# A change to a kernel

A Trainium2 kernel in raw Bass. Each change is traced through the code before it is run; then its result is given, and at the end why.

## The inputs

From the reference program:

~~~python
D_MODEL = 1024
BATCH = 1
SEQ = 256
DEPTH = 2
HEAD_DIM = 64
ROPE_THETA = 10000.0
NORM_EPS = 1e-6
Q_BLOCK = 128
D_FF = 2816
A_HEADS = 4
IDX_HEADS = 4
IDX_DIM = 64
DSA_TOPK_MAX = 256
B_HEADS = 4
MOBA_BLOCK = 256
MOBA_TOPK = 3
C_HEADS = 8
C_GROUPS = 2
C_REP = C_HEADS // C_GROUPS
CMP_BLOCK = 32
CMP_STRIDE = 16
CMP_HIDDEN = 128
SLC_BLOCK = 64
SLC_TOPN = 16
WINDOW = 512
FORCE_SCORE = 1e30
N_BRANCH = 3
A_WIDTH = A_HEADS * HEAD_DIM
B_WIDTH = B_HEADS * HEAD_DIM
C_WIDTH = C_HEADS * HEAD_DIM
IN_SIZES = (A_WIDTH, 2 * HEAD_DIM, IDX_HEADS * IDX_DIM, IDX_DIM, IDX_HEADS, 3 * B_WIDTH, C_WIDTH, 6 * C_GROUPS * HEAD_DIM, 3 * C_HEADS, N_BRANCH * D_MODEL)
IN_COLS = sum(IN_SIZES)
kernel_name = 'hybrid_dsa_moba_nsa_macaron'
_drawn_inputs = setup_inputs
def setup_inputs(seed: int = 0) -> dict:
    key = jax.random.key(seed)
    k = jax.random.split(key, 22)
    L, D = DEPTH, D_MODEL
    def nrm(kk, shape, fan_in):
        return jax.random.normal(kk, shape, jnp.float32) * (fan_in ** -0.5)
    def gain(kk, shape):
        return 1.0 + 0.05 * jax.random.normal(kk, shape, jnp.float32)
    cmp_in = CMP_BLOCK * HEAD_DIM
    return {
        'x': jax.random.normal(k[0], (BATCH, SEQ, D), jnp.float32),
        'ffn1_norm': gain(k[1], (L, D)),
        'ffn1_w_gate': nrm(k[2], (L, D, D_FF), D),
        'ffn1_w_up': nrm(k[3], (L, D, D_FF), D),
        'ffn1_w_down': nrm(k[4], (L, D_FF, D), D_FF),
        'mix_norm': gain(k[5], (L, D)),
        'w_in': nrm(k[6], (L, D, IN_COLS), D),
        'cmp_pos_k': 0.1 * jax.random.normal(k[7], (L, CMP_BLOCK, HEAD_DIM), jnp.float32),
        'cmp_w1_k': nrm(k[8], (L, cmp_in, CMP_HIDDEN), cmp_in),
        'cmp_w2_k': nrm(k[9], (L, CMP_HIDDEN, HEAD_DIM), CMP_HIDDEN),
        'cmp_pos_v': 0.1 * jax.random.normal(k[10], (L, CMP_BLOCK, HEAD_DIM), jnp.float32),
        'cmp_w1_v': nrm(k[11], (L, cmp_in, CMP_HIDDEN), cmp_in),
        'cmp_w2_v': nrm(k[12], (L, CMP_HIDDEN, HEAD_DIM), CMP_HIDDEN),
        'w_branch_a': nrm(k[13], (L, A_WIDTH, D), A_WIDTH),
        'w_branch_b': nrm(k[14], (L, B_WIDTH, D), B_WIDTH),
        'w_branch_c': nrm(k[15], (L, C_WIDTH, D), C_WIDTH),
        'w_out': nrm(k[16], (L, D, D), D),
        'ffn2_norm': gain(k[17], (L, D)),
        'ffn2_w_gate': nrm(k[18], (L, D, D_FF), D),
        'ffn2_w_up': nrm(k[19], (L, D, D_FF), D),
        'ffn2_w_down': nrm(k[20], (L, D_FF, D), D_FF),
        'final_norm': gain(k[21], (D,)),
    }
def setup_inputs(seed=0):
    import zlib
    import numpy as np
    out = dict(_drawn_inputs(seed))
    spreads = {}
    factors = {'cmp_pos_k': 8.0}
    for name, (base, spread) in spreads.items():
        noise = np.random.default_rng([zlib.crc32(name.encode()), seed]).standard_normal(out[name].shape)
        drawn = base * np.exp(spread * noise) if base else spread * noise
        out[name] = jnp.asarray(drawn.astype(out[name].dtype))
    for name, factor in factors.items():
        out[name] = (out[name] * factor).astype(out[name].dtype)
    return out
~~~

## The kernel

This version passes the check below. Parts that the changes do not touch are left out, as marked.

~~~python
from contextlib import ExitStack
import numpy as np
import concourse.bass as bass
from concourse import mybir
F32 = mybir.dt.float32
F32R = mybir.dt.float32r
BF16 = mybir.dt.bfloat16
ALU = mybir.AluOpType
ACT = mybir.ActivationFunctionType
AX_X = mybir.AxisListType.X
ds = bass.ds
P = 128
SEQ, D, DFF, DEPTH = 256, 1024, 2816, 2
NT = SEQ // P
KD = D // P
HD = 64
# ... lines 17 to 28 left out
NPROJ = M_G
LASTU = NPROJ - 5 * 512
SLAB = 2048
FSTEP = 256
NSTEP = DFF // FSTEP
# ... lines 34 to 39 stand in the diff
KBLK = {"A": 0, "I": 1, "S": 2, "W": 4}
BKEYS, NTURN, NKB, NPAIR = 6, 8, 6, 3
ROPE = {
    0: [(A_Q, 4, ("first", 0)), (A_K, 1, ("pair", 0, 0))],
    1: [(I_Q, 4, ("first", 2)), (I_K, 1, ("pair", 0, 1)), (B_Q, 4, ("first", 4))],
    2: [(B_K, 4, ("first", BKEYS))],
# ... lines 46 to 62 left out
PIECE = {p[:2]: n for n, p in enumerate([p for p in FIRST if p[1] + p[2] < 4])}
# ... lines 64 to 69 left out
def build(nc, x_in, ffn1_w_gate, ffn1_w_up, ffn1_w_down, w_in, cmp_w1_k, cmp_w2_k, cmp_w1_v, cmp_w2_v,
# ... lines 71 to 73 left out
    with ctx:
        def sb(name, shape, dt=F32):
            return ctx.enter_context(nc.sbuf_tensor(name, shape, dt))
        def sem(name):
            return ctx.enter_context(nc.semaphore(name))
        raw = sb("raw", [P, 3, SLAB])
        whi = sb("whi", [P, 3, SLAB], F32R)
        wlo = sb("wlo", [P, 3, SLAB], F32R)
        x = sb("x", [P, NT, D])
        ht_hi = sb("ht_hi", [P, KD, SEQ], F32R)
        ht_lo = sb("ht_lo", [P, KD, SEQ], F32R)
        at_hi = sb("at_hi", [P, 2, SEQ], F32R)
        at_lo = sb("at_lo", [P, 2, SEQ], F32R)
        bt_hi = sb("bt_hi", [P, 2, SEQ], F32R)
        bt_lo = sb("bt_lo", [P, 2, SEQ], F32R)
        scr = sb("scr", [P, 4 * SEQ])
# ... lines 90 to 95 stand in the diff
        rs_2 = gr[:, 768:1792].rearrange("p (t b c) -> p t b c", t=NT, b=4)
        turned_1 = gr[:, 2048:4096].rearrange("p (q c) -> p q c", q=4)
        cmpm = gr[:, 3072:4096].rearrange("p (v j c) -> p v j c", v=2, j=16)
# ... lines 99 to 106 left out
        hid_rows = p_t[:, 2, 0:P]
        w1_k = sb("w1_k", [P, 1024])
        pr = sb("proj", [P, NT, NPROJ])
# ... lines 110 to 118 stand in the diff
        cos_s = sb("cos_s", [P, NT, HD])
        sin_s = sb("sin_s", [P, NT, HD])
        rtmp = prob[:, 0, 0:NT * 8 * HD].rearrange("p (t h c) -> p t h c", t=NT, h=8)
        xg = gr[:, D:3 * D].rearrange("p (m c) -> p m c", m=4)
# ... lines 123 to 131 left out
        rows = sb("rows", [112, P])
# ... lines 133 to 137 left out
        rstd = sb("rstd", [P, NT])
# ... lines 139 to 154 left out
        ps = ctx.enter_context(nc.psum_tensor("ps", [P, 8, 512], F32))
# ... lines 156 to 168 left out
        slab_used = sem("slab_used")
# ... lines 170 to 186 left out
        x_new = sem("x_new")
        xt_ps = sem("xt_ps")
        hth = sem("hth")
        htl = sem("htl")
        ssq_done = sem("ssq_done")
        rstd_ready = sem("rstd_ready")
        sub_out = sem("sub_out")
        silu_done = sem("silu_done")
# ... lines 195 to 202 stand in the diff
        fill_ps = sem("fill_ps")
        fill_a = sem("fill_a")
        crossed = [sem(f"crossed{n}") for n in range(2)]
# ... lines 206 to 243 left out
        def slot(s):
            return of(s)[1] % 3
# ... lines 246 to 248 left out
        def wait_used(eng, l, s):
            i, c = of(s)
            eng.wait_ge(slab_used, l * LAYER_SLABS + i * 3 + (c + 1 + 3))
# ... lines 252 to 294 left out
        HID_T, K_OUT, V_OUT = slice(256, 320), slice(320, 352), slice(352, 416)
        def heads_bank(n):
            return 5 if n == 3 else 7
        def heads_parts(n):
            return ((at_hi, at_lo), (bt_hi, bt_lo), (ht_hi[:, 4:6, :], ht_lo[:, 4:6, :]),
                    (ht_hi[:, 6:8, :], ht_lo[:, 6:8, :]))[n]
# ... lines 301 to 304 left out
        def by_pe(l, f, i):
            return isinstance(i, int) and l == f == i == 0
        def final(i):
            return isinstance(i, int) and i == NSTEP - 1
        def gate_slab(f, i):
# ... lines 310 to 322 stand in the diff
                eng.wait_ge(at_ps, 1)
# ... lines 324 to 354 stand in the diff
        def fill_bank(f):
            return 4 + f % 4
        def copy_fill(copy, f):
            bank = fill_bank(f)
            block, b = FILLS[f]
            if block is None:
                v = b
                for g in range(2):
                    src = ps[g * HD:(g + 1) * HD, bank, 0:SEQ]
# ... lines 364 to 373 left out
        def load_piece(eng, p, parts=(0, 1)):
            s, r0, nk = p
            v = raw[:, s, piece_cols(p)].rearrange("p (k c) -> p k c", k=nk)
            row, col = 512 * (s % 2) + r0 * P, FSTEP * (s // 2)
            done = first_in[PIECE[p[:2]]] if p[:2] in PIECE else raw_in[s]
            for j in parts:
                part = (ffn1_w_gate, ffn1_w_up)[j][ds(0, 1), ds(row, nk * P), ds(col, FSTEP)].rearrange("a (k p) c -> p (a k) c", p=P)
                eng.dma_start(v[:, :, j * FSTEP:(j + 1) * FSTEP], part).then_inc(done, 16)
# ... lines 382 to 392 left out
        def _(dve):
# ... lines 394 to 401 left out
            def convert(l, s, w=SLAB):
                wait_raw(dve, l, s)
                wait_hi(dve, l, s)
                i, c = of(s)
                wait_used(dve, l, (i, c - 3))
                n = slot(s)
                nc.vector.tensor_tensor(wlo[:, n, 0:w], raw[:, n, 0:w], whi[:, n, 0:w].bitcast(F32),
                                        ALU.subtract).then_inc(lo_done, 1)
# ... lines 410 to 419 left out
            def prep(l, n, banks, blocks=range(4), cols_of=None):
                for k in cols_of or [2 * b + j for b in blocks for j in range(2)]:
                    if l == n == k == 0:
                        dve.wait_ge(head_hi, 1)
                    elif head_block(l, n, k // 2):
                        dve.wait_ge(hth, k + 1)
                    elif k % 2 == 0:
                        dve.wait_ge(hth, (l * 3 + n) * KD + k + 2)
                    src = turned_x(l, n, k, banks)
                    nc.vector.scalar_tensor_tensor(ht_lo[:, k, :], src, gain(l, n, k),
                                                   ht_hi[:, k, :].bitcast(F32), ALU.mult,
                                                   ALU.subtract).then_inc(htl, 1)
            def residual(l, n, bank0, factor, last_slab, banks=None):
                for g in range(4):
# ... lines 434 to 442 left out
                    nc.vector.scalar_tensor_tensor(xv, ps[:, bank0 + g, :], factor, xv, ALU.mult,
                                                   ALU.add).then_inc(x_new, 1)
                if banks:
                    prep(l, n + 1, banks, [1])
            def products(l, f, i):
                r = l * 2 + f
                for t in range(NT):
                    dve.wait_ge(silu_done, r * (2 * NSTEP) + i * 2 + t + 1)
                    bank = t + step_bank(f, i)
# ... lines 452 to 474 stand in the diff
                    dve.wait_ge(head_ps, 1)
                    dve.wait_ge(setup_v, 1)
                    nc.vector.tensor_scalar(ht_hi[:, 0, :], turned_x(0, 0, 0, (2, 3)), gain(0, 0, 0), None, ALU.mult)\
# ... lines 478 to 493 left out
                products(l, f, 0)
                if l == f == 0:
                    convert(l, s0 + 3)
                else:
                    turn_product(l, f, 0)
# ... lines 499 to 523 stand in the diff
                    dve.wait_ge(tables_in, TABLE_DMAS * 16)
                dve.wait_ge(proj_done, l * 12 + 2 * u + 2)
                for c0, nh, place in ROPE[u]:
                    src = pr[:, :, c0:c0 + nh * HD].rearrange("p t (h c) -> p t h c", h=nh)
                    into, b0 = {"first": rs_1, "second": rs_2, "pair": pairs}[place[0]], place[1]
                    if nh == 1:
                        dst = into[:, :, b0:b0 + 1, place[2] * HD:place[2] * HD + HD]
                    else:
                        dst = into[:, :, b0:b0 + nh // 2, :].rearrange("p t b (e c) -> p t (b e) c", e=2)
# ... lines 533 to 843 left out
        def _(pool):
# ... lines 845 to 883 left out
            for part in x_in_sb:
                pool.wait_ge(part, 16)
            pool.sem_inc(x_new, 4)
            def norm(p):
                pool.wait_ge(ssq_done, p * NT + NT)
                apart(pool)
                nc.gpsimd.tensor_scalar(msq[:, :], ssq[:, :], 1.0 / D, EPS, ALU.mult, ALU.add).then_inc(rstd_ready, 1)
                pool.wait_ge(rstd_ready, p * 3 + 1)
                nc.gpsimd.tensor_tensor(rstd[:, :], msq[:, :], mhalf[:, :], ALU.pow).then_inc(rstd_ready, 1)
                pool.wait_ge(rstd_ready, p * 3 + 2)
                apart(pool)
                nc.gpsimd.tensor_scalar(hrstd[:, :], rstd[:, :], 0.5, None, ALU.mult).then_inc(rstd_ready, 1)
            def cross(l, n):
                wait_step(pool, l, ("turn", n))
                for a in range(4):
                    for q in range(4):
                        dst = (qk_1, qk_2)[n][32 * q:32 * q + 32, :, :, 32 * a:32 * a + 32, :]
                        src = turned[n][32 * a:32 * a + 32, q, :].rearrange("p (e c) -> p e c", e=4 * NT)
# ... lines 902 to 908 stand in the diff
                norm(l * 3 + 1)
                cross(l, 0)
# ... lines 911 to 913 left out
                for w in range(6):
                    for t in range(NT):
# ... lines 916 to 918 left out
                        nc.gpsimd.tensor_scalar(gv, gv, 0.5, 0.5, ALU.mult, ALU.add).then_inc(gate_ready, 1)
# ... lines 920 to 925 left out
        def _(eng):
            eng.dma_start(rows[:, :], rows_dram).then_inc(rows_in, 16)
            load_piece(eng, FIRST[0], (1,))
            def convert(l, s, w=SLAB):
                wait_raw(eng, l, s)
                i, c = of(s)
                wait_used(eng, l, (i, c - 3))
                n = slot(s)
                nc.scalar.activation(whi[:, n, 0:w], raw[:, n, 0:w], ACT.Copy).then_inc(hi_done, 1)
# ... lines 935 to 942 left out
            def squares(p):
                for t in range(NT):
                    nc.scalar.activation(p_t[:, t, :].bitcast(BF16), x[:, t, :], ACT.Square,
                                         accum_out=ssq[:, t:t + 1]).then_inc(ssq_done, 1)
            def prep(l, n, banks, blocks=range(4), cols_of=None):
                for k in cols_of or [2 * b + j for b in blocks for j in range(2)]:
                    if l == n == k == 0:
                        eng.sem_inc(hth, 1)
# ... lines 951 to 955 left out
                    src = turned_x(l, n, k, banks)
                    nc.scalar.activation(ht_hi[:, k, :], src, ACT.Copy,
                                         scale=gain(l, n, k)).then_inc(hth, 1)
                if n == 1 and 3 in blocks:
                    squares(l * 3 + n)
            def silu(l, f, i, first):
                r = l * 2 + f
                wait_used(eng, l, gate_slab(f, i))
                for t in range(NT):
                    if not first:
                        eng.wait_ge(act_done, r * (2 * NSTEP) + i * 2)
                    nc.scalar.activation(sg[:, t, :], ps[:, t + step_bank(f, i), 0:FSTEP], ACT.Silu,
# ... lines 968 to 976 stand in the diff
                    for m, p in enumerate(FIRST):
                        convert_piece(p)
# ... lines 979 to 989 left out
                if f == 1:
                    warm_up(ACT.Silu)
                eng.wait_ge(rstd_ready, (l * 3 + n) * 3 + 3)
                silu(l, f, 0, True)
                if l == f == 0:
                    convert(l, s0 + 3)
# ... lines 996 to 1019 stand in the diff
                wait_used(eng, l, FFN_SLABS + (2 * u + 1 if u < 5 else 12))
                for t in range(NT):
                    nc.scalar.activation(pr[:, t, u * 512:u * 512 + w], ps[:, 2 * (u % 2) + t, 0:w], ACT.Copy,
                                         scale=rstd[:, t:t + 1]).then_inc(proj_done, 1)
            def gates(l, w):
                wait_used(eng, l, FFN_SLABS + 14 + 2 * w)
                for t in range(NT):
                    nc.scalar.activation(gate[:, t, w // 2, (w % 2) * 512:(w % 2 + 1) * 512], ps[:, t, :], ACT.Tanh,
                                         scale=hrstd[:, t:t + 1]).then_inc(gate_t, 1)
            def exps(l, e, before=None):
# ... lines 1030 to 1043 left out
                if e == 2:
                    wait_step(eng, l, ("index", 1))
# ... lines 1046 to 1057 left out
            def prob_out(l, e, f):
                eng.wait_ge(pt_ps, l * PT_LAYER + fills_before(e) + f + 1)
                if PAIRS[e] == "C":
                    nc.scalar.activation(pc_t, ps[:, pt_bank(e, f), 0:SEQ], ACT.Copy).then_inc(pt_a, 1)
# ... lines 1062 to 1160 left out
        def _(pe):
# ... lines 1162 to 1165 left out
            def ready(l, s):
                wait_hi(pe, l, s)
                wait_lo(pe, l, s)
# ... lines 1169 to 1183 left out
            def by_pieces(l, s, kk, k, first, banks, wh, wl, start, stop):
# ... lines 1185 to 1197 left out
                for n in (0, 2, 1) if early else (0, 1, 2):
                    if n == 1:
                        weights(first_lo, wait_lo)
# ... lines 1201 to 1207 left out
            def wide(l, s, k0, nk, banks, width, kstart, kstop, first=False, n=0, between={}, pieces=False):
# ... lines 1209 to 1212 left out
                for kk in range(nk):
# ... lines 1214 to 1219 left out
                    if first:
                        pe.wait_ge(htl, (l * 3 + n) * KD + k + 1)
# ... lines 1222 to 1225 left out
                ins.then_inc(slab_used, 1)
            def tall(l, s, hi, lo, k0, bank0, start, stop, signal=None, between={}, bank_of=lambda g: g,
# ... lines 1228 to 1231 left out
                for g in order:
# ... lines 1233 to 1235 left out
                    for j in range(2):
                        ins = three(ps[:, bank0 + bank_of(g), :], hi[:, k0 + j, t * P:(t + 1) * P],
                                    lo[:, k0 + j, t * P:(t + 1) * P], wv[:, j, half * 512:(half + 1) * 512],
                                    wr[:, j, half * 512:(half + 1) * 512], start and j == 0, stop and j == 1)
                    if g == 3:
                        ins.then_inc(slab_used, 1)
                    elif signal is not None:
# ... lines 1243 to 1249 stand in the diff
                    b = step_bank(f, i)
# ... lines 1251 to 1256 stand in the diff
                for j in range(2):
                    for t in range(NT):
                        ins = nc.tensor.transpose(ps[:, 2, j * SEQ + t * P:j * SEQ + (t + 1) * P],
                                                  act[:, t, j * P:(j + 1) * P], ident[:, :])
                ins.then_inc(at_ps, 1)
            def down(l, f, i, s, start=False, between={}, order=range(4)):
# ... lines 1263 to 1269 stand in the diff
            def ffn(l, f):
                s0, last = f * (FFN_SLABS + MIX_SLABS), NSTEP - 1
                banks = (2, 3) if f == 0 else (4, 5)
                if f == l == 0:
                    prep(l, 0, banks, [0])
                    idle_matmuls(2)
                    gate_up(l, f, 0, True, {1: lambda: prep(0, 0, banks, [1]), 3: lambda: prep(0, 0, banks, [2, 3])})
                else:
                    gate_up(l, f, 0, True, {2: lambda: prep(l, 2 * f, banks, [2, 3])})
                wide(l, s0 + 2, 0, 4, (0, 1), 512, 0, KD - 1, pieces=l == f == 0)
                if by_pe(l, f, 0):
# ... lines 1281 to 1293 stand in the diff
                    prep(l, n, (2, 3), [1])
                else:
                    down(l, f, last, s0 + FFN_SLABS - 1, order=LAST_ORDER)
            def fill(l, f):
                bank = fill_bank(f)
                last = next((g for g in range(f - 1, -1, -1) if fill_bank(g) == bank), None)
# ... lines 1300 to 1305 left out
                for t in range(NT):
                    cols_out = slice(t * P, (t + 1) * P)
                    if block is not None:
                        src = pairs[:, t, block, :]
                    else:
                        c0 = (C_KC, C_VC)[b]
                        src = pr[:, t, c0:c0 + P]
                    ins = nc.tensor.transpose(ps[:, bank, cols_out], src, ident[:, :])
                ins.then_inc(fill_ps, 1)
            def compress(l):
                for v in range(2):
                    pe.wait_ge(w1_in[v], (l + 1) * 32)
                for j in range(8):
                    for half in range(2):
                        for v in range(2):
                            r0 = 2 * CPAD * (2 * half + v)
                            ins = nc.tensor.matmul(ps[r0:r0 + 2 * CPAD, 7, 0:P], cmpm[:, v, 8 * half + j, :],
                                                   w1[v][half][:, j, :], start=j == 0, stop=j == 7,
                                                   skip_group_check=True)
# ... lines 1325 to 1508 left out
            nc.tensor.transpose(ps[:, 0, 0:112], rows[:, :], ident[0:112, 0:112]).then_inc(setup_pe, 1)
# ... lines 1510 to 1514 left out
        def _(sp):
            def load(l, s, parts):
                i, c = of(s)
                before = c - 3
                sp.wait_ge(lo_done, l * LAYER_SLABS + i * 3 + before + 1 + 3)
                for dst, src in parts:
                    sp.dma_start(dst, src).then_inc(raw_in[slot(s)], 16)
            def rows_cols(w, l, r0, nk, c0, n):
                v = w[ds(l, 1), ds(r0, nk * P), ds(c0, n)]
                return v.rearrange("a (k p) c -> p (a k) c", p=P)
            def slab(s, nk):
                return lambda w: raw[:, slot(s), 0:nk * w].rearrange("p (k c) -> p k c", k=nk)
            def load_gate_up(l, s, wg, wu, a, col):
                v = slab(s, 4)(512)
                load(l, s, [(v[:, :, 0:FSTEP], rows_cols(wg, l, 512 * a, 4, col, FSTEP)),
                            (v[:, :, FSTEP:], rows_cols(wu, l, 512 * a, 4, col, FSTEP))])
# ... lines 1531 to 1536 left out
            def load_halves(l, s, w, r0, nk, c0, n):
                v = slab(s, nk)(n)
                h = nk // 2
                load(l, s, [(v[:, 0:h, :], rows_cols(w, l, r0, h, c0, n)),
                            (v[:, h:nk, :], rows_cols(w, l, r0 + h * P, nk - h, c0, n))])
            def ffn(l, f, wg, wu, wd):
                s0 = f * (FFN_SLABS + MIX_SLABS)
                i0 = 1
                if l == f == 0:
                    load_first()
                    load_gate_up(l, s0 + 3, wg, wu, 1, FSTEP)
                    load_halves(l, s0 + 4, wd, 0, 2, 0, D)
                    i0 = 2
                else:
# ... lines 1551 to 1571 stand in the diff
                S = FFN_SLABS
                for m in range(10):
                    load_halves(l, S + m, w_in, 512 * (m % 2), 4, 512 * (m // 2), 512)
                sp.wait_ge(ssq_done, (l * 3 + 1) * NT + NT)
                sp.wait_ge(slab_used, l * LAYER_SLABS + FFN_SLABS + 3)
                for v, a, w in ((0, 0, cmp_w1_k), (1, 0, cmp_w1_v), (1, 1, cmp_w1_v)):
                    sp.dma_start(w1[v][a], rows_cols(w, l, 8 * a * P, 8, 0, P)).then_inc(w1_in[v], 16)
                for m, k0, nk in M_LAST:
                    load_halves(l, S + m, w_in, k0 * P, nk, 5 * 512, LASTU)
                for q in range(12):
                    if q == 2:
                        sp.wait_ge(crossed[0], (l + 1) * 256)
                        sp.dma_start(w1[0][1], rows_cols(cmp_w1_k, l, 8 * P, 8, 0, P)).then_inc(w1_in[0], 16)
# ... lines 1585 to 1595 left out
            for m in (0, 1, 3):
                sp.wait_ge(scaled_out[m], 1)
                sp.dma_start(out_part(m), xg[:, m, :]).then_inc(out_done, 16)
            sp.wait_ge(out_done, 4 * 16)
# ... lines 1600 to 1623 left out
~~~

## The check

Each version is built for the chip and then run in the instruction-level simulator with its race detector on. The run must end, and the outputs must be finite and agree with the reference within bounds. A version can fail by a data race, a semaphore race, a deadlock, NaN or inf, wrong values, a read of memory that it has not written, or a refusal by the build. The simulator fills memory that was never written with NaN and refuses most reads of bytes that still belong to an earlier tile. The race detector takes semaphore waits and drains, with what follows from them, as order. Queue order serves between TensorE's matmuls and transposes, except in the row-tile case below; on another engine it does not order a compute instruction's write after an earlier compute instruction's read, whatever the distance. It also counts as data races, when nothing orders them, two engines on one PSUM bank and 32-partition quadrant, reads included; two matmuls from different row tiles of one tiling mode into one bank and quadrant; and two Pool instructions in which different Q7 cores both read or both write the same 16 partitions, the cores being counted from each operand's start partition. A wait on an engine's compute instruction covers its earlier compute instructions. Most reads of SBUF or PSUM bytes last written under another tensor's name are refused, padding included.

## Change 1, to the kernel above

~~~diff
--- before.py
+++ after.py
@@ -34,6 +34,10 @@
 FFN_SLABS = 3 * NSTEP
 MIX_SLABS = 33
 LAYER_SLABS = 2 * FFN_SLABS + MIX_SLABS
+PAIR = NSTEP - 3
+PAIR_SLAB = 3 * PAIR - 1
+OUT_SLAB = PAIR_SLAB + 6
+SUMS = ["T1", "T3", "T2", "T4"]
 M_LAST = ((10, 0, 3), (11, 3, 3), (12, 6, 2))
 M_B, M_A, M_C = 25, 26, 27
 QBLK = {"A": 0, "I": 2, "B": 4}
@@ -90,6 +94,33 @@
         sg = scr[:, 0:512].rearrange("p (t c) -> p t c", t=NT)
         act = scr[:, 512:1024].rearrange("p (t c) -> p t c", t=NT)
         kvs = scr[:, :].rearrange("p (v g c) -> p v g c", v=2, g=2)
+        with ExitStack() as ffn_only:
+            def sums(name, dt):
+                return ffn_only.enter_context(nc.sbuf_tensor(name, [P, SLAB], dt))
+            sum_hi, sum_raw = {}, {}
+            for n in reversed(SUMS):
+                sum_hi[n] = sums(f"{n}_hi", F32R)
+                sum_raw[n] = sums(f"{n}_raw", F32)
+            side_hi_all = sums("side_hi", F32R)
+            side_raw_all = sums("side_raw", F32)
+            act_blocks = ffn_only.enter_context(nc.sbuf_tensor("act_blocks", [P, 1024], F32))
+        with ExitStack() as ffn_rest:
+            def rests(name, dt):
+                return ffn_rest.enter_context(nc.sbuf_tensor(name, [P, SLAB], dt))
+            sum_lo = {}
+            for n in reversed(SUMS):
+                gated_all = rests(f"gated_{n}", F32)
+                sum_lo[n] = rests(f"{n}_lo", F32R)
+            rests("side_gap", F32)
+            side_lo_all = rests("side_lo", F32R)
+        side_hi, side_raw, side_lo = ([v[:, 512 * n:512 * n + 512].rearrange("p (k c) -> p k c", k=4) for n in range(4)]
+                                      for v in (side_hi_all, side_raw_all, side_lo_all))
+        m1_out = scr[:, 0:512]
+        m5_out, u2, v57, up_1 = (sum_raw["T1"][:, 512 * n:512 * n + 512] for n in range(4))
+        up_0, gate_1 = v57, m5_out
+        sg_2, act_2 = (gated_all[:, 1024 * n:1024 * n + 1024].rearrange("p (t c) -> p t c", t=NT) for n in range(2))
+        act_turns = [(v[:, 0:512], v[:, 512:1024]) for v in
+                     (act_blocks, sum_raw["T3"][:, 0:1024], sum_raw["T3"][:, 1024:2048])]
         gr = sb("gates", [P, NT * 3 * D])
         gate = gr[:, :].rearrange("p (b t c) -> p t b c", t=NT, b=3)
         pairs = gr[:, 0:768].rearrange("p (t b c) -> p t b c", t=NT, b=NPAIR)
@@ -110,9 +141,6 @@
         w1 = [[v.rearrange("p (j c) -> p j c", j=8) for v in halves] for halves in
               ((w1_k[:, :], gr[:, 2048:3072]),
                (w1_v[:, :], p_t[:, 0:2, :].rearrange("p f c -> p (f c)")))]
-        pr_all = pr[:, :, :].rearrange("p t c -> p (t c)")
-        act_b = pr_all[:, 4096:4608]
-        act_x = pr_all[:, 4608:5120]
         pc_t = w1_k[:, 0:SEQ]
         sc_t = w1_k[:, SEQ:2 * SEQ]
         turned = [turned_1, prob_all[:, 1024:3072].rearrange("p (q c) -> p q c", q=4)]
@@ -195,8 +223,18 @@
         act_done = sem("act_done")
         at_ps = sem("at_ps")
         act_turned = sem("act_turned")
-        act_crossed = sem("act_crossed")
-        act_crossed_rest = sem("act_crossed_rest")
+        act_crossed = [sem(f"act_crossed{n}") for n in range(3)]
+        act_crossed_rest = [sem(f"act_crossed_rest{n}") for n in range(3)]
+        part_in = [sem(f"part_in{n}") for n in range(4)]
+        side_sum = sem("side_sum")
+        side_h = sem("side_h")
+        side_l = sem("side_l")
+        sum_done = sem("sum_done")
+        sum_h = sem("sum_h")
+        sum_l = sem("sum_l")
+        pair_ps = sem("pair_ps")
+        pair_out = sem("pair_out")
+        pair_sum = sem("pair_sum")
         ath = sem("ath")
         atl = sem("atl")
         proj_done = sem("proj_done")
@@ -310,13 +348,13 @@
             s0 = f * (FFN_SLABS + MIX_SLABS)
             if not isinstance(i, int):
                 return (i, s0)
-            return s0 + (1 if i == 0 else 3 * i - 1 if final(i) else 3 * i)
+            return s0 + (1 if i == 0 else OUT_SLAB - 1 if final(i) else 3 * i)
         def step_bank(f, i):
             return (first_bank(f) if i == 0 else 2 if final(i) else 0) if isinstance(i, int) else 0
         def direct(i):
-            return isinstance(i, int) and i in (0, NSTEP - 1)
+            return isinstance(i, int) and i == 0
         def crossings(l, f, i):
-            return (l * 2 + f) * (NSTEP - 2) + i - 1
+            return l * 2 + f + 1 if n_set(i) else (l * 2 + f) * PAIR + i
         def wait_turned(eng, l, f, i):
             r = l * 2 + f
             if by_pe(l, f, i):
@@ -324,31 +362,37 @@
             elif direct(i):
                 eng.wait_ge(act_turned, r * NSTEP + i)
             else:
-                eng.wait_ge(act_crossed, (crossings(l, f, i) + 1) * (16 * len(BY_ACT)))
-                eng.wait_ge(act_crossed_rest, (crossings(l, f, i) + 1) * (16 * len(BY_POOL)))
+                eng.wait_ge(act_crossed[n_set(i)], crossings(l, f, i) * (16 * len(BY_ACT)))
+                eng.wait_ge(act_crossed_rest[n_set(i)], crossings(l, f, i) * (16 * len(BY_POOL)))
         BY_ACT = [(3, 0), (3, 1), (3, 2), (3, 3), (2, 3)]
         BY_POOL = [(a, q) for a in range(4) for q in range(4) if (a, q) not in BY_ACT]
-        def act_quarters(rows, b):
-            return act_b[rows, 128 * b:128 * b + 128], act_x[rows, 128 * b:128 * b + 128]
+        def n_set(i):
+            return i - PAIR if isinstance(i, int) and i > PAIR else 0
+        def act_set(i):
+            return act_turns[n_set(i)]
         def cross_act(eng, l, f, i, blocks, done):
             eng.wait_ge(act_turned, (l * 2 + f) * NSTEP + i)
             apart(eng)
             for a, q in blocks:
-                eng.dma_start(act_quarters(slice(32 * q, 32 * q + 32), a)[1],
-                              act_quarters(slice(32 * a, 32 * a + 32), q)[0]).then_inc(done, 16)
+                blocks_in, blocks_out = act_set(i)
+                eng.dma_start(blocks_out[32 * q:32 * q + 32, P * a:P * a + P],
+                              blocks_in[32 * a:32 * a + 32, P * q:P * q + P]).then_inc(done[n_set(i)], 16)
         def turned_product(l, f, i):
-            src = ps[:, 2, :] if by_pe(l, f, i) else act_x
             if by_pe(l, f, i):
-                return src.rearrange("p (e a c) -> p e a c", e=4, a=4)
-            return src.rearrange("p (a e c) -> p e a c", e=4, a=4)
+                return ps[:, 2, :].rearrange("p (e a c) -> p e a c", e=4, a=4)
+            return act_set(i)[1].rearrange("p (a e c) -> p e a c", e=4, a=4)
         def by_blocks(part):
             return part.rearrange("p j c -> p (j c)").rearrange("p (e a c) -> p e a c", e=4, a=4)
         def act_parts(i):
-            if isinstance(i, int) and i == NSTEP - 2:
+            if isinstance(i, int) and i == PAIR:
                 return [h[:, 0:2, :] for h in (bt_hi, bt_lo)]
             if final(i):
                 return [h[:, KD - 2:KD, :] for h in (ht_hi, ht_lo)]
             return [h[:, :, :] for h in (at_hi, at_lo)]
+        def quadrant(parts, m, k):
+            return [h[:, 4 * k:4 * k + 4, P * m:P * m + P] for h in parts]
+        def by_side(part):
+            return part.rearrange("p k c -> p (k c)")
         PT_ACT = 1 + 3 * (len(PAIRS) - 2)
         def acts_before(e):
             return 0 if e <= 1 else 1 + 3 * (e - 2)
@@ -452,23 +496,82 @@
                     nc.vector.scalar_tensor_tensor(act[:, t, :], ps[:, bank, FSTEP:2 * FSTEP], rstd[:, t:t + 1],
                                                    sg[:, t, :], ALU.mult, ALU.mult).then_inc(act_done, 1)
             def turn_product(l, f, i):
-                dve.wait_ge(act_done, (l * 2 + f) * (2 * NSTEP) + i * 2 + 2)
+                dve.wait_ge(act_done, (l * 2 + f) * (2 * NSTEP) + (PAIR * 2 + 4 if i == PAIR else i * 2 + 2))
                 if direct(i):
                     src = act.rearrange("p t (j c) -> p t j c", j=2)
-                    dst = act_x.rearrange("p (a j t c) -> p a t j c", a=4, j=2, t=NT)
+                    dst = act_set(0)[1].rearrange("p (a j t c) -> p a t j c", a=4, j=2, t=NT)
                     for a in range(4):
                         for q in range(0, P, 32):
                             ins = nc.vector.transpose(dst[q:q + 32, a], src[32 * a:32 * a + 32, :, :, q:q + 32])
                 else:
-                    dst = act_b.rearrange("p (q j t c) -> p t q j c", q=4, j=2, t=NT)
+                    src = act
+                    if PAIR <= i <= PAIR + 1:
+                        src = act_2[:, :, FSTEP * (i - PAIR):FSTEP * (i - PAIR) + FSTEP]
+                    dst = act_set(i)[0].rearrange("p (q j t c) -> p t q j c", q=4, j=2, t=NT)
                     for t in range(NT):
-                        ins = nc.vector.transpose(dst[:, t], act[:, t, :].rearrange("p (j q c) -> p q j c", j=2, q=4))
+                        ins = nc.vector.transpose(dst[:, t], src[:, t, :].rearrange("p (j q c) -> p q j c", j=2, q=4))
                 ins.then_inc(act_turned, 1)
             def act_rest(l, f, i):
                 dve.wait_ge(ath, (l * 2 + f) * NSTEP + i + 1)
                 hi, lo = act_parts(i)
                 nc.vector.tensor_tensor(by_blocks(lo), turned_product(l, f, i), by_blocks(hi).bitcast(F32),
                                         ALU.subtract).then_inc(atl, 1)
+            def side_sums(l, f):
+                r, done = l * 2 + f, [0]
+                dve.wait_ge(hth, (l * 3 + 2 * f) * KD + KD)
+                dve.wait_ge(htl, (l * 3 + 2 * f) * KD + KD)
+                (h11, l11), (h12, l12), (h21, l21), (h22, l22) = (
+                    [v.bitcast(F32) for v in quadrant((ht_hi, ht_lo), m, k)] for m in range(2) for k in range(2))
+                s1, s2, s3, s4 = side_raw
+                for o, a, b, op in ((s1, h21, h22, ALU.add), (s3, h11, h21, ALU.subtract), (s1, s1, l21, ALU.add),
+                                    (s3, s3, l11, ALU.add), (s1, s1, l22, ALU.add), (s3, s3, l21, ALU.subtract),
+                                    (s2, s1, h11, ALU.subtract), (s2, s2, l11, ALU.subtract),
+                                    (s4, h12, s2, ALU.subtract), (s4, s4, l12, ALU.add)):
+                    if done[0]:
+                        dve.wait_ge(side_sum, r * 10 + done[0])
+                    nc.vector.tensor_tensor(o, a, b, op).then_inc(side_sum, 1)
+                    done[0] += 1
+            def side_rest(l, f, m):
+                dve.wait_ge(side_h, (l * 2 + f) * 4 + m + 1)
+                nc.vector.tensor_tensor(side_lo[m], side_raw[m], side_hi[m].bitcast(F32), ALU.subtract).then_inc(side_l, 1)
+            def block_sum(l, f, m):
+                r = l * 2 + f
+                b11, b12, b22, b21 = (sum_raw[n][:, :] for n in SUMS)
+                o, a, b, parts = ((b11, b12, b11, (0, 1)), (b12, b22, b12, (2,)), (b22, b22, b11, ()),
+                                  (b21, b21, b22, (3,)))[m]
+                for n in parts:
+                    dve.wait_ge(part_in[n], (r + 1) * 32)
+                if m:
+                    dve.wait_ge(sum_done, r * 4 + m)
+                nc.vector.tensor_tensor(o, a, b, ALU.subtract).then_inc(sum_done, 1)
+            def sum_rest(l, f, m):
+                dve.wait_ge(sum_h, (l * 2 + f) * 4 + m + 1)
+                n = SUMS[m]
+                nc.vector.tensor_tensor(sum_lo[n][:, :], sum_raw[n][:, :], sum_hi[n][:, :].bitcast(F32), ALU.subtract)\
+                    .then_inc(sum_l, 1)
+            def pair_sums(l, f):
+                r = l * 2 + f
+                dve.wait_ge(pair_out, r * 2 + 2)
+                dve.wait_ge(pair_ps, r * 4 + 2)
+                nc.vector.tensor_tensor(v57, ps[:, 0, :], m5_out, ALU.add).then_inc(pair_sum, 1)
+                dve.wait_ge(pair_ps, r * 4 + 3)
+                nc.vector.tensor_tensor(u2, ps[:, 3, :], m1_out, ALU.add).then_inc(pair_sum, 1)
+                dve.wait_ge(pair_sum, r * 5 + 2)
+                nc.vector.tensor_tensor(up_1, v57, u2, ALU.add).then_inc(pair_sum, 1)
+            def pair_products(l, f):
+                r, s0 = l * 2 + f, f * (FFN_SLABS + MIX_SLABS)
+                dve.wait_ge(pair_sum, r * 5 + 3)
+                wait_used(dve, l, s0 + PAIR_SLAB + 3)
+                nc.vector.tensor_tensor(up_0, ps[:, 2, :], u2, ALU.add).then_inc(pair_sum, 1)
+                dve.wait_ge(pair_sum, r * 5 + 4)
+                dve.wait_ge(silu_done, r * (2 * NSTEP) + PAIR * 2 + 2)
+                nc.vector.scalar_tensor_tensor(act_2[:, 0, :], up_0, rstd[:, 0:1], sg_2[:, 0, :], ALU.mult,
+                                               ALU.mult).then_inc(act_done, 2)
+                dve.wait_ge(pair_ps, r * 4 + 4)
+                nc.vector.tensor_tensor(gate_1, ps[:, 0, :], u2, ALU.add).then_inc(pair_sum, 1)
+                dve.wait_ge(silu_done, r * (2 * NSTEP) + PAIR * 2 + 4)
+                nc.vector.scalar_tensor_tensor(act_2[:, 1, :], up_1, rstd[:, 1:2], sg_2[:, 1, :], ALU.mult,
+                                               ALU.mult).then_inc(act_done, 2)
             def ffn(l, f):
                 n, s0 = 2 * f, f * (FFN_SLABS + MIX_SLABS)
                 if f == l == 0:
@@ -499,25 +602,41 @@
                 convert(l, s0 + 4)
                 act_rest(l, f, 0)
                 last = NSTEP - 1
-                with dve.Fori(1, last - 1) as i:
-                    convert(l, (i, s0 + 2))
+                for i in range(1, PAIR):
+                    w = SLAB // 2 if i == PAIR - 1 else SLAB
+                    convert(l, s0 + 3 * i + 2, w)
                     products(l, f, i)
                     turn_product(l, f, i)
-                    convert(l, (i, s0 + 3))
-                    convert(l, (i, s0 + 4))
+                    convert(l, s0 + 3 * i + 3, w)
+                    convert(l, s0 + 3 * i + 4)
+                    if i == 1:
+                        side_sums(l, f)
+                    if i == 2:
+                        for m in range(4):
+                            side_rest(l, f, m)
+                    for m in {3: (0,), 4: (1, 2), 5: (3,)}.get(i, ()):
+                        block_sum(l, f, m)
+                    for m in {5: (0,), 6: (1, 2), 7: (3,)}.get(i, ()):
+                        sum_rest(l, f, m)
                     act_rest(l, f, i)
-                convert(l, s0 + 3 * last - 1)
-                products(l, f, last - 1)
-                turn_product(l, f, last - 1)
-                convert(l, s0 + 3 * last)
-                act_rest(l, f, last - 1)
-                convert(l, s0 + 3 * last + 1)
+                convert(l, s0 + PAIR_SLAB + 3)
+                convert(l, s0 + PAIR_SLAB + 4)
+                pair_sums(l, f)
+                convert(l, s0 + PAIR_SLAB + 5)
+                pair_products(l, f)
+                turn_product(l, f, PAIR)
+                turn_product(l, f, PAIR + 1)
+                convert(l, s0 + OUT_SLAB)
+                convert(l, s0 + OUT_SLAB + 1)
                 products(l, f, last)
                 turn_product(l, f, last)
-                convert(l, s0 + 3 * last + 2)
+                act_rest(l, f, PAIR)
+                convert(l, s0 + OUT_SLAB + 2)
+                act_rest(l, f, PAIR + 1)
+                convert(l, s0 + OUT_SLAB + 3)
                 act_rest(l, f, last)
                 if not ends(l, f):
-                    convert(l, s0 + 3 * last + 3)
+                    convert(l, s0 + FFN_SLABS)
                     residual(l, n, 4, 0.5, s0 + FFN_SLABS - 1, (2, 3))
             def rope(l, u):
                 if u == 0:
@@ -902,7 +1021,9 @@
                         pool.dma_start(dst.rearrange("p g t c b -> p (g t) (c b)"), src).then_inc(crossed[n], 16)
             def ffn(l, f):
                 norm(l * 3 + 2 * f)
-                with pool.Fori(1, NSTEP - 1) as i:
+                with pool.Fori(1, PAIR) as i:
+                    cross_act(pool, l, f, i, BY_POOL, act_crossed_rest)
+                for i in range(PAIR, NSTEP):
                     cross_act(pool, l, f, i, BY_POOL, act_crossed_rest)
             for l in range(DEPTH):
                 ffn(l, 0)
@@ -968,9 +1089,21 @@
                                          scale=rstd[:, t:t + 1]).then_inc(silu_done, 1)
             def act_round(l, f, i):
                 wait_turned(eng, l, f, i)
-                if not isinstance(i, int):
-                    wait_used(eng, l, (i, f * (FFN_SLABS + MIX_SLABS) + 1))
+                if 0 < i < PAIR:
+                    wait_used(eng, l, f * (FFN_SLABS + MIX_SLABS) + 3 * i + 1)
+                if i == PAIR + 1:
+                    wait_used(eng, l, f * (FFN_SLABS + MIX_SLABS) + OUT_SLAB)
                 nc.scalar.activation(by_blocks(act_parts(i)[0]), turned_product(l, f, i), ACT.Copy).then_inc(ath, 1)
+            def side_round(l, f):
+                r = l * 2 + f
+                eng.wait_ge(side_sum, r * 10 + 10)
+                for n in range(4):
+                    nc.scalar.activation(side_hi[n], side_raw[n], ACT.Copy).then_inc(side_h, 1)
+            def sum_round(l, f, m):
+                eng.wait_ge(sum_done, (l * 2 + f) * 4 + m + 1)
+                nc.scalar.activation(sum_hi[SUMS[m]][:, :], sum_raw[SUMS[m]][:, :], ACT.Copy).then_inc(sum_h, 1)
+            def pair_silu(l, f, t, src):
+                nc.scalar.activation(sg_2[:, t, :], src, ACT.Silu, scale=rstd[:, t:t + 1]).then_inc(silu_done, 2)
             def ffn(l, f):
                 n, s0 = 2 * f, f * (FFN_SLABS + MIX_SLABS)
                 if f == l == 0:
@@ -996,24 +1129,42 @@
                 convert(l, s0 + 4)
                 act_round(l, f, 0)
                 last = NSTEP - 1
-                with eng.Fori(1, last - 1) as i:
-                    convert(l, (i, s0 + 2))
+                for i in range(1, PAIR):
+                    w = SLAB // 2 if i == PAIR - 1 else SLAB
+                    convert(l, s0 + 3 * i + 2, w)
                     silu(l, f, i, False)
-                    convert(l, (i, s0 + 3))
+                    convert(l, s0 + 3 * i + 3, w)
                     cross_act(eng, l, f, i, BY_ACT, act_crossed)
-                    convert(l, (i, s0 + 4))
+                    convert(l, s0 + 3 * i + 4)
+                    if i == 2:
+                        side_round(l, f)
+                    for m in {4: (0,), 5: (1, 2), 6: (3,)}.get(i, ()):
+                        sum_round(l, f, m)
                     act_round(l, f, i)
-                convert(l, s0 + 3 * last - 1)
-                silu(l, f, last - 1, False)
-                convert(l, s0 + 3 * last)
-                cross_act(eng, l, f, last - 1, BY_ACT, act_crossed)
-                act_round(l, f, last - 1)
-                convert(l, s0 + 3 * last + 1)
+                convert(l, s0 + PAIR_SLAB + 3)
+                wait_used(eng, l, s0 + PAIR_SLAB + 1)
+                nc.scalar.activation(m1_out, ps[:, 1, :], ACT.Copy).then_inc(pair_out, 1)
+                convert(l, s0 + PAIR_SLAB + 4)
+                eng.wait_ge(pair_ps, (l * 2 + f) * 4 + 1)
+                nc.scalar.activation(m5_out, ps[:, 2, :], ACT.Copy).then_inc(pair_out, 1)
+                convert(l, s0 + PAIR_SLAB + 5)
+                wait_used(eng, l, s0 + PAIR_SLAB + 2)
+                pair_silu(l, f, 0, ps[:, 1, :])
+                convert(l, s0 + OUT_SLAB)
+                eng.wait_ge(pair_sum, (l * 2 + f) * 5 + 5)
+                pair_silu(l, f, 1, gate_1)
+                cross_act(eng, l, f, PAIR, BY_ACT, act_crossed)
+                cross_act(eng, l, f, PAIR + 1, BY_ACT, act_crossed)
+                convert(l, s0 + OUT_SLAB + 1)
                 silu(l, f, last, False)
-                convert(l, s0 + 3 * last + 2)
+                act_round(l, f, PAIR)
+                convert(l, s0 + OUT_SLAB + 2)
+                cross_act(eng, l, f, last, BY_ACT, act_crossed)
+                act_round(l, f, PAIR + 1)
+                convert(l, s0 + OUT_SLAB + 3)
                 act_round(l, f, last)
                 if not ends(l, f):
-                    convert(l, s0 + 3 * last + 3)
+                    convert(l, s0 + FFN_SLABS)
                     convert(l, s0 + FFN_SLABS + 1)
             def project_out(l, u):
                 w = 512 if u < 5 else LASTU
@@ -1243,7 +1394,9 @@
                         ins.then_inc(signal, 1)
             def gate_up(l, f, i, first=False, between={}):
                 r, s0 = l * 2 + f, f * (FFN_SLABS + MIX_SLABS)
-                if not first and not final(i):
+                if final(i):
+                    pe.wait_ge(pair_sum, r * 5 + 4)
+                elif not first:
                     pe.wait_ge(act_done, r * (2 * NSTEP) + i * 2)
                 for a in range(2):
                     s = gate_slab(f, i) - 1 + a if isinstance(i, int) else (i, s0 - 1 + a)
@@ -1251,6 +1404,39 @@
                     head = l == f == 0 and first
                     wide(l, s, 4 * a, 4, (b, b + 1), 512, 0, KD - 1, first, 2 * f,
                          between if a == 0 else {}, head)
+            def gate_up_pair(l, f):
+                r, s0 = l * 2 + f, f * (FFN_SLABS + MIX_SLABS)
+                halves = (ht_hi, ht_lo)
+                s1, s2, s3, s4 = zip(side_hi, side_lo)
+                def from_ring(s, nk):
+                    ready(l, s)
+                    return [v[:, slot(s), 0:nk * 512].rearrange("p (k c) -> p k c", k=nk) for v in (whi, wlo)]
+                def from_sums(n):
+                    pe.wait_ge(sum_l, r * 4 + SUMS.index(n) + 1)
+                    return [v[:, :].rearrange("p (k c) -> p k c", k=4) for v in (sum_hi[n], sum_lo[n])]
+                def product(bank, side, weights, start, k0=0):
+                    (xh, xl), (wh, wl) = side, weights
+                    for k in range(wh.shape[1]):
+                        first = start and k0 + k == 0
+                        o, xs = ps[:, bank, :], [v[:, k0 + k, :] for v in (xh, xl)]
+                        nc.tensor.matmul(o, xs[0], wh[:, k, :], start=first, stop=False, skip_group_check=True)
+                        nc.tensor.matmul(o, xs[0], wl[:, k, :], start=False, stop=False, skip_group_check=True)
+                        ins = nc.tensor.matmul(o, xs[1], wh[:, k, :], start=False,
+                                               stop=not start and k0 + k == 3, skip_group_check=True)
+                    return ins
+                pe.wait_ge(act_done, r * (2 * NSTEP) + PAIR * 2)
+                for h in range(2):
+                    product(1, quadrant(halves, 0, 0), from_ring(s0 + PAIR_SLAB + h, 2), True, 2 * h)\
+                        .then_inc(slab_used, 1)
+                pe.wait_ge(side_l, r * 4 + 4)
+                product(2, s1, from_sums("T1"), True).then_inc(pair_ps, 1)
+                product(0, s3, from_sums("T3"), True).then_inc(pair_ps, 1)
+                product(3, s2, from_sums("T2"), True).then_inc(pair_ps, 1)
+                pe.wait_ge(pair_out, r * 2 + 2)
+                product(1, quadrant(halves, 0, 1), from_ring(s0 + PAIR_SLAB + 2, 4), False).then_inc(slab_used, 1)
+                product(2, s4, from_ring(s0 + PAIR_SLAB + 3, 4), False).then_inc(slab_used, 1)
+                pe.wait_ge(pair_sum, r * 5 + 1)
+                product(0, quadrant(halves, 1, 1), from_sums("T4"), False).then_inc(pair_ps, 1)
             def turn(l, f, i):
                 r = l * 2 + f
                 pe.wait_ge(act_done, r * (2 * NSTEP) + i * 2 + 2)
@@ -1263,7 +1449,7 @@
                 pe.wait_ge(atl, (l * 2 + f) * NSTEP + i + 1)
                 if final(i):
                     tall(l, s, ht_hi, ht_lo, KD - 2, 4, False, True, sub_out, between, order=order)
-                elif isinstance(i, int) and i == NSTEP - 2:
+                elif isinstance(i, int) and i == PAIR:
                     tall(l, s, bt_hi, bt_lo, 0, 4, False, False, None, between)
                 else:
                     tall(l, s, at_hi, at_lo, 0, 4, start, False, None, between)
@@ -1281,13 +1467,13 @@
                     turn(l, f, 0)
                 wide(l, s0 + 3, 4, 4, (0, 1), 512, 0, KD - 1)
                 down(l, f, 0, s0 + 4, start=True)
-                with pe.Fori(2, last - 1) as i:
+                with pe.Fori(2, PAIR) as i:
                     gate_up(l, f, i)
                     down(l, f, i - 1, (i, s0 + 1))
-                gate_up(l, f, last - 1)
+                gate_up_pair(l, f)
                 gate_up(l, f, last)
-                down(l, f, last - 2, s0 + 3 * last)
-                down(l, f, last - 1, s0 + 3 * last + 1)
+                for n in range(3):
+                    down(l, f, PAIR - 1 + n, s0 + OUT_SLAB + n)
                 if not ends(l, f):
                     n = 2 * f + 1
                     down(l, f, last, s0 + FFN_SLABS - 1, between={3: lambda: prep(l, n, (2, 3), [0])})
@@ -1551,21 +1737,41 @@
                     for a in range(2):
                         load_gate_up(l, s0 + a, wg, wu, a, 0)
                 last = NSTEP - 1
-                with sp.Fori(i0, last - 1) as i:
+                r = l * 2 + f
+                parts = [(n, h) for n in range(4) for h in range(2)]
+                def load_part():
+                    if not parts:
+                        return
+                    n, h = parts.pop(0)
+                    w, row = ((wg, 0), (wu, 0), (wu, 512), (wg, 512))[n]
+                    dst = sum_raw[SUMS[n]][:, :].rearrange("p (k c) -> p k c", k=4)[:, 2 * h:2 * h + 2, :]
+                    sp.dma_start(dst, rows_cols(w, l, row + 256 * h, 2, PAIR * FSTEP, 512)).then_inc(part_in[n], 16)
+                for i in range(i0, PAIR):
+                    if i == 2:
+                        sp.wait_ge(x_new, (l * 3 + 2 * f) * 4 + 4)
+                        sp.wait_ge(ssq_done, (l * 3 + 2 * f) * NT + NT)
                     for a in range(2):
-                        load_gate_up(l, (i, s0 - 1 + a), wg, wu, a, i * FSTEP)
-                    load_halves(l, (i, s0 + 1), wd, i * FSTEP - FSTEP, 2, 0, D)
-                for i in (last - 1, last):
-                    for a in range(2):
-                        load_gate_up(l, gate_slab(f, i) - 1 + a, wg, wu, a, i * FSTEP)
-                for i in (last - 2, last - 1):
-                    load_halves(l, s0 + 2 * last + 2 + i, wd, i * FSTEP, 2, 0, D)
+                        load_gate_up(l, s0 + 3 * i - 1 + a, wg, wu, a, i * FSTEP)
+                        if i >= 2:
+                            load_part()
+                    load_halves(l, s0 + 3 * i + 1, wd, i * FSTEP - FSTEP, 2, 0, D)
+                    if i >= 2:
+                        load_part()
+                assert not parts
+                for h in range(2):
+                    load_halves(l, s0 + PAIR_SLAB + h, wg, 256 * h, 2, PAIR * FSTEP, 512)
+                load_halves(l, s0 + PAIR_SLAB + 2, wg, 512, 4, PAIR * FSTEP, 512)
+                load_halves(l, s0 + PAIR_SLAB + 3, wu, 512, 4, PAIR * FSTEP, 512)
+                for a in range(2):
+                    load_gate_up(l, s0 + PAIR_SLAB + 4 + a, wg, wu, a, last * FSTEP)
+                for n in range(3):
+                    load_halves(l, s0 + OUT_SLAB + n, wd, (PAIR - 1 + n) * FSTEP, 2, 0, D)
                 if l == f == 0:
                     for dst, src in table_loads():
                         sp.dma_start(dst, src).then_inc(tables_in, 16)
                 load_halves(l, s0 + FFN_SLABS - 1, wd, DFF - FSTEP, 2, 0, D)
                 if ends(l, f):
-                    sp.wait_ge(x_new, (l * 3 + 2) * 4 + 4)
+                    wait_used(sp, l, s0 + PAIR_SLAB + 4)
                     sp.dma_start(gr[:, 0:D], final_norm.rearrange("(a d) -> a d", a=1).broadcast_to([P, D]))\
                         .then_inc(setup_w, 16)
             def mixer(l):
~~~

### Trace

1. Hunks, in order.
   - Constants: PAIR=8, PAIR_SLAB=23, OUT_SLAB=29, SUMS.
   - Buffers: two closed stacks laid before `gr` (T*_hi/T*_raw/side/act_blocks, and gated/T*_lo/side_lo), with views `m1_out`, `m5_out`, `u2`, `v57`, `up_1`, `sg_2`, `act_2`, `act_turns`; `act_b`/`act_x` in `pr` removed.
   - Semaphores: crossing pairs split in three; part_in, side_*, sum_*, pair_* added.
   - Helpers: `direct` is now only i=0; `crossings`, `n_set`, `act_parts`, `quadrant`.
   - DVE: side sums, block sums, pair sums and products, unrolled ffn.
   - Pool: crossing loop extended to step 10.
   - ACT: side/sum rounds, `pair_silu`, unrolled ffn.
   - PE: `gate_up_pair` in banks 0-3, final gate_up waiting on pair_sum, three late downs.
   - SP: `load_part`, new slab order, final_norm wait changed.

2. Overlay layout. Each stack entry is 8192 bytes per partition. The first holds T4_hi, T4_raw, T2_hi, T2_raw, T3_hi, T3_raw, T1_hi, T1_raw, side_hi, side_raw, act_blocks: 10×8192+4096=86016 bytes. The second starts at the same base: gated_T4 over T4_hi, T4_lo over T4_raw, and so on, then side_gap over side_hi and side_lo over side_raw. So `sum_rest` writes low parts in place over raw bytes that it reads under the raw name. `gated_all` keeps its last loop value, T1, so sg_2 and act_2 lie over T1_hi. `gr` and later tensors share these bytes. Sizes of several tensors between `gr` and `cos_s` are left out, so where the 86016 bytes end cannot be formed.

3. Does the algebra hold? With b11=T1, b12=T3, b22=T2, b21=T4, `load_part` fills gate rows 0, up rows 0, up rows 512, gate rows 512. The differences are T1=b12−b11, T3=b22−b12, T2=b22−T1, and T4=b21−T2 (sign reversed). Sides: s1=A21+A22, s2=s1−A11, s3=A11−A21, s4=A12−s2. Bank 1 is A11·b11+A12·b21, gate of tile 0. u2=s2·T2+M1. Bank 2 is s1·T1+s4·b22; plus u2 it is up of tile 0. v57+u2 is up of tile 1. Bank 0 after the T4 product, plus u2, is gate of tile 1, the reversed sign serving the addition. All four are right.

4. Slabs. At i=7 the converts are 23 (w=1024), 24 (w=1024), 25 full. Slabs 23/24 hold two k rows of 512 each, matching `from_ring(...,2)`. Then 26, 27, 28, 29, 30, 31, 32 in the same order on ACT, DVE and SP. gate_slab(10)=28, so gate_up(10) takes 27 and 28. Downs 7, 8, 9 take 29-31 and down 10 takes 32. The last PE Fori trip, i=7, runs down 6 on slab 22. Each load has two DMAs.

5. Counts for one r. silu_done: 16 after i=7, then 18, 20 and 22; the waits PAIR*2+2 and +4 are 18 and 20. act_done goes 18, 20, 22 likewise, and `silu(last)` waits 20. pair_ps has four increments, pair_out two, pair_sum five. Set 0 crosses i=1..8, count r*8+i; sets 1 and 2 cross once, count r+1. act_turned has no i=0 increment at r=0, yet r=0 i=1 waits 1 and gets 1; r=1 i=0 waits 11 after 10+1. These agree.

6. PSUM collisions? PE starts after act_done 16, so banks 0/1 are free of step 7. ACT reads bank 1 after slab 24, and PE returns there only after `pair_out` 2. ACT reads bank 2 after pair_ps 1, and PE returns after the same wait. DVE reads bank 0 after pair_ps 2; the T4 product waits pair_sum 1. Bank 3 is read after pair_ps 3 and bank 2 after slab 26; gate_up(10) into 2/3 waits pair_sum 4, covering both. Bank 1's silu follows slab 25, after PE's last bank-1 write of the pair. The Trainium skill says that the hardware permits a synchronised read in the middle of an accumulation, which covers bank 0 on the chip; the pair's matmuls also set `skip_group_check=True`.

7. In-place hazards. block_sum m waits sum_done m, so overwriting T3 follows its read. `sum_rest(0)` overwrites T1 after block_sum 3's wait covered block_sum 2's read. sum_rest(2) overwrites T2, read by block_sum 3: at i=6 `turn_product` waited an act_done from a later DVE instruction, covering that read. m5_out overwrites T1_lo after pair_ps 1. v57→up_0 waits pair_sum 3; m5_out→gate_1 waits pair_sum 4. m1_out reuses sg: step 7's reader is covered by act_done 16 through PE, and `silu(last)` waits act_done 20, after u2.

8. Crossing buffers. turn_product(9) writes T3_raw after pair_ps 2, when PE has read T3_lo; the destination is rewritten under T3_raw before any read. Set 0 input is rewritten only after act_rest(i−1), which follows the crossing's full DMA counts. The Trainium skill says only the full increment means landed data, and both engines' counts are waited for.

9. at/bt/ht reuse. act_round(1..7) waits slab 3i+1, the previous down. Step 8 uses bt; step 9 uses at after slab 29, down 7. Step 10 writes ht columns 6-7 after gate_up(10) was consumed, through the crossing chain; side_sums read them long before.

10. Deadlock? ACT: convert 26 needs slab 23 used, which needs only act_done 16 and DVE's convert 23. m5_out needs pair_ps 1, needing side_l 4 and sum_l 1, done by i=7. convert 28 needs slab 25, whose product needs pair_out 2, already issued. pair_silu(1) needs gate_1, needing T4 and pair_sum 1. act_round(9) needs down 7, whose atl came from i=7. DVE's convert 32 waits ACT's convert 32, after act_round(9). No cycle appears. block_sum(0) at i=3 needs T3's second half, which SP issues after slab 8, before slab 9.

11. Entry to the overlay. SP waits x_new and ssq_done before its first part, so squares in `p_t` and earlier phase reads precede it. side_sums wait hth and htl; act_blocks' first writes follow silu, hence rstd and ssq_done. The mixer's w1 loads wait slab FFN_SLABS−1. final_norm into `gr[:, 0:D]` overlays T4_hi and waits slab 27, issued by PE after T4. Does any mixer constant set once live under the overlay? The allocation and Pool setup lines are left out; nothing printed shows one.

12. Operand legality. Each new DVE add has at most one PSUM input and writes SBUF. Matmul outputs are 512 fp32 in one bank. Side operands are produced as F32R. The `then_inc(..., 2)` on compute instructions departs from the Trainium skill's step of 1 for compute semaphores; the kernel already uses `sem_inc(x_new, 4)`, though that is a different instruction. This stays a small risk.

13. Weighing: no fault follows from the printed lines. The riskiest new access is the reuse of T1's bytes for m5_out, closed by `eng.wait_ge(pair_ps, (l * 2 + f) * 4 + 1)`. What remains is the unseen end of the 86016-byte overlay and persistent data inside it. The forecast is a pass.

Verdict before the run: it passes the check (chance of passing: 75 in 100).

### Result

The version passed the check. It also gave the right result on a Trainium2 chip.

## Why change 1 passed

A near version failed with a semaphore race:

~~~text
SemaphoreRace: Activation (I-3373) waits for semaphore $142 act_crossed >= 640, which can be met by Activation (I-3352) (incremented it to 576), Activation (I-3353) (incremented it to 592), Activation (I-3354) (incremented it to 608), Activation (I-3355) (incremented it to 624), Activation (I-3356) (incremented it to 640) and also by Activation (I-3359) (incremented it to 656), Activation (I-3360) (incremented it to 672), Activation (I-3361) (incremented it to 688), Activation (I-3362) (incremented it to 704), Activation (I-3363) (incremented it to 720): on hardware the wait may pass after either.
~~~

From that version to this one:

~~~diff
--- before.py
+++ after.py
@@ -224,6 +224,6 @@
         at_ps = sem("at_ps")
         act_turned = sem("act_turned")
-        act_crossed = sem("act_crossed")
-        act_crossed_rest = sem("act_crossed_rest")
+        act_crossed = [sem(f"act_crossed{n}") for n in range(3)]
+        act_crossed_rest = [sem(f"act_crossed_rest{n}") for n in range(3)]
         part_in = [sem(f"part_in{n}") for n in range(4)]
         side_sum = sem("side_sum")
@@ -355,5 +355,5 @@
             return isinstance(i, int) and i == 0
         def crossings(l, f, i):
-            return (l * 2 + f) * (NSTEP - 1) + i - 1
+            return l * 2 + f + 1 if n_set(i) else (l * 2 + f) * PAIR + i
         def wait_turned(eng, l, f, i):
             r = l * 2 + f
@@ -363,10 +363,12 @@
                 eng.wait_ge(act_turned, r * NSTEP + i)
             else:
-                eng.wait_ge(act_crossed, (crossings(l, f, i) + 1) * (16 * len(BY_ACT)))
-                eng.wait_ge(act_crossed_rest, (crossings(l, f, i) + 1) * (16 * len(BY_POOL)))
+                eng.wait_ge(act_crossed[n_set(i)], crossings(l, f, i) * (16 * len(BY_ACT)))
+                eng.wait_ge(act_crossed_rest[n_set(i)], crossings(l, f, i) * (16 * len(BY_POOL)))
         BY_ACT = [(3, 0), (3, 1), (3, 2), (3, 3), (2, 3)]
         BY_POOL = [(a, q) for a in range(4) for q in range(4) if (a, q) not in BY_ACT]
+        def n_set(i):
+            return i - PAIR if isinstance(i, int) and i > PAIR else 0
         def act_set(i):
-            return act_turns[i - PAIR if isinstance(i, int) and i > PAIR else 0]
+            return act_turns[n_set(i)]
         def cross_act(eng, l, f, i, blocks, done):
             eng.wait_ge(act_turned, (l * 2 + f) * NSTEP + i)
@@ -375,5 +377,5 @@
                 blocks_in, blocks_out = act_set(i)
                 eng.dma_start(blocks_out[32 * q:32 * q + 32, P * a:P * a + P],
-                              blocks_in[32 * a:32 * a + 32, P * q:P * q + P]).then_inc(done, 16)
+                              blocks_in[32 * a:32 * a + 32, P * q:P * q + P]).then_inc(done[n_set(i)], 16)
         def turned_product(l, f, i):
             if by_pe(l, f, i):
~~~

The break was easiest at the pair's tail. ACT issues `cross_act(eng, l, f, PAIR, BY_ACT, act_crossed)` and the call for `PAIR + 1` back to back, and only later waits in `act_round(l, f, PAIR)`. Both crossings can be in flight when step 8 is waited for.

What keeps it right is `.then_inc(done[n_set(i)], 16)` with a wait on `act_crossed[n_set(i)]`: steps 8, 9 and 10 count on separate semaphores. At r=0, step 8 waits for 640 (8 × 80) on set 0, step 9 for 80 on set 1, step 10 for 80 on set 2. Pool's `act_crossed_rest` is split likewise, 176 per crossing.

Steps 1 to 8 may share set 0. ACT issues crossing i+1 after `act_round(l, f, i)`. Pool issues it after `act_turned`, which DVE raises for i+1 only after `act_rest` of i.

The near version has one `act_crossed`. Its wait for 640 is step 8's: I-3352 to I-3356 reach 640, and step 9's I-3359 to I-3363 go on to 720, so step 9's completions could stand in for step 8's. The message gives that rule. The DMA skill page agrees: two DMAs in flight on one semaphore can pass a wait before the first has landed, and stale reads were seen on trn2. The near version on a chip: not run.

The trace in hindsight. The forecast was right. Steps 5 and 8 come nearest the deciding point. Step 5 counts "sets 1 and 2 cross once", and step 8 rests on the full increment, but neither asks whether step 9's increments could meet step 8's wait. The risk that broke the near version was therefore not named. Step 11 rested on left-out lines about constants under the overlay, and step 2 left its end open; the simulator pass and the right chip result find no fault from either. The chip result also settles step 12's doubt about `then_inc(..., 2)` for this kernel.

To carry over. When a change issues a second group of DMAs before the first group's wait, check that each increment of the second is ordered after that wait or after the increments that the wait counts; groups with neither order must not share a semaphore when that wait counts only the first group.
